# A change to a kernel

A Trainium2 kernel in raw Bass. Each change is traced through the code before it is run; then its result is given, and at the end why.

## The inputs

From the reference program:

~~~python
D_MODEL = 2048
BATCH = 1
SEQ = 256
DEPTH = 1
HEAD_DIM = 128
DIL_GROUPS = ((128, 1), (512, 4), (2048, 16))
HEADS_PER_DIL_GROUP = 4
N_HEADS_A = HEADS_PER_DIL_GROUP * len(DIL_GROUPS)
N_HEADS_B = 4
WIDTH_A = N_HEADS_A * HEAD_DIM
WIDTH_B = N_HEADS_B * HEAD_DIM
A_OUT = HEADS_PER_DIL_GROUP * HEAD_DIM
D_IN = 3 * WIDTH_A + 3 * WIDTH_B + 2 * D_MODEL
D_FF = 5632
CONV_WIDTH = 3
PLE_DIM = 256
BLOCK = 128
RMS_EPS = 1e-6
ALIBI_MAX = 8.0
DEPTH_2 = 2
CTX_LEN = 256
GRID_W = 64
EPS = 1e-6
POOL_WINDOWS = (2, 4, 8, 16)
POOL_W = D_MODEL // 2
POOL_GROUP = POOL_W // len(POOL_WINDOWS)
CONV_W = D_MODEL // 2
CONV_K = 3
EVEN_IN = 2 * POOL_W + 4 * CONV_W
HG_DK = 128
HG_HEADS = D_MODEL // HG_DK
HG_DV = D_MODEL // HG_HEADS
HG_K = HG_HEADS * HG_DK
HG_V = HG_HEADS * HG_DV
ODD_IN = 3 * HG_K + 2 * HG_V
CHUNK = 64
N_EVEN = (DEPTH_2 + 1) // 2
N_ODD = DEPTH_2 // 2
_drawn_inputs = setup_inputs
def setup_inputs(seed=0):
    out = dict(first_inputs(seed))
    for name, value in second_inputs(seed + 1).items():
        if name != "x":
            out[name + "_2"] = value
    return out
def setup_inputs(seed=0):
    import zlib
    import numpy as np
    out = dict(_drawn_inputs(seed))
    spreads = {}
    factors = {'conv_b': 6.645,
     'ctx_2': 4.322,
     'c_ctx_2': 5.385,
     'ada_b_2': 5.484,
     'post_g_2': 4.877,
     'ev_pool_scale_2': 5.483,
     'ev_conv_b_2': 33.071,
     'od_onorm_g_2': 7.424,
     'lb_logits_2': 4.428}
    for name, (base, spread) in spreads.items():
        noise = np.random.default_rng([zlib.crc32(name.encode()), seed]).standard_normal(out[name].shape)
        drawn = base * np.exp(spread * noise) if base else spread * noise
        out[name] = __import__('jax').numpy.asarray(drawn.astype(out[name].dtype))
    for name, factor in factors.items():
        out[name] = (out[name] * factor).astype(out[name].dtype)
    return out
~~~

## The kernel

This version passes the check below. Parts that the changes do not touch are left out, as marked.

~~~python
import numpy as np
import concourse.bass as bass
from concourse import mybir
F32 = mybir.dt.float32
F32R = mybir.dt.float32r
BF16 = mybir.dt.bfloat16
I32 = mybir.dt.int32
ALU = mybir.AluOpType
ACT = mybir.ActivationFunctionType
AX = mybir.AxisListType
D = 2048
T = 256
NT = D // 128
DFF = 5632
NF = DFF // 128
NUP = NF // 2
EPS = 1e-6
# ... lines 18 to 23 stand in the diff
    at = 0
    for name, n in (("g_mix_pre", 16), ("g_ffn_pre", 16),
                    ("pre0", 16), ("pre1", 16), ("post0", 16), ("post1", 16), ("pscale", 8),
# ... lines 27 to 40 left out
class Plan:
    def __init__(self):
        self.chunks, self.splits, self.by = [], [], {}
# ... lines 44 to 48 left out
        ch = Chunk()
        ch.src, ch.kt, ch.cols, ch.i = src, kt, cols, None
        ch.c, ch.rate = len(self.chunks), self.rate
        ch.slot, ch.landed = ch.c % RING, 16 * (ch.c // RING + 1)
        ch.wide = wide
        ch.muls, ch.sums, ch.outs, ch.turns, ch.loads = [], [], [], [], []
# ... lines 55 to 64 left out
        ch.n = self.products
# ... lines 66 to 70 left out
        G = Group()
        G.cols, G.K, G.kt, G.N, G.tm, G.raw, G.wide, G.first = cols, K, kt, N, tm, raw, wide, first
        G.j0, G.j1 = part or (0, K // kt)
# ... lines 74 to 81 left out
        G.freed, G.base = G.use + 1, 2 * G.s
        G.halves, G.early = range(0), ()
        G.chunks = []
# ... lines 85 to 87 left out
        G.done = G.chunks[-1].n
        self.by[name] = G
        return G
    def modulate(self, W):
        steps = [(l, pair, n) for l in range(2) for pair in range(6) for n in range(16)]
# ... lines 93 to 101 left out
        self.steps = steps
        due, at, m = 0.0, 2 * RING, 0
        for ch in self.chunks:
# ... lines 105 to 147 left out
        for half in range(2):
# ... lines 149 to 160 left out
        G = p.group(f"av{j}", W, 256 * j, 256, NT, 2 * T)
# ... lines 162 to 171 left out
        G = p.group(f"ev{g}", A["ev_w_out"], g * 512, 512, NT, 2 * T, tm=True)
        G.base = 4 * (1 - g % 2)
# ... lines 174 to 195 left out
    for ch in p.splits:
# ... lines 197 to 200 left out
        S = m.S
        self.blocks, self.parts = blocks, parts
        self.ss = m.SN[:, at:at + blocks * parts].rearrange("p (b j) -> p b j", b=blocks)
        self.rs = m.SN[:, at + blocks * parts:at + blocks * (parts + 1)]
        self.s_sq, self.s_sum = S(row + "_sq"), S(row + "_sum")
        self.s_root, self.s_rs = S(row + "_root"), S(row + "_rs")
        self.n_sq, self.n = m.norms.get(row, (0, 0))
        m.norms[row] = (self.n_sq + blocks * parts, self.n + 1)
class Split:
    def __init__(self, m, row, hi, lo, n):
        S = m.S
        self.hi, self.lo, self.n = hi, lo, n
        self.s_h, self.s_l = S(row + "_h"), S(row + "_l")
        self.n_l = m.rows.get(row, 0)
        m.rows[row] = self.n_l + n
class Turned(Split):
    def __init__(self, m, row, hi, lo, scaled, hn, t, both=None, third=7):
        super().__init__(m, row, hi, lo, NT)
        self.both = both
        S = m.S
        self.s_n, self.s_p, self.s_t = S(row + "_n"), S(row + "_p"), S(row + "_t")
        self.scaled, self.hn, self.t = scaled, hn, t
        self.third = third
        self.n_p, self.n_n = m.turns.get(row, (0, 0))
        m.turns[row] = (self.n_p + NT, self.n_n + 4 * scaled)
        self.n_t = m.whole.get(row, 0)
        m.whole[row] = self.n_t + (NT // 2 if t else 0)
    def bank(self, m, k):
        return m.PS[(4, 5, self.third)[k % 3]][:, 0:T]
def cut(t, a=None, b=None):
    if a is None:
        return lambda k: t[:, k, :]
    return lambda k: t[:, k, a:b]
class Memory:
    def __init__(self, nc, A):
        self.nc, self.A = nc, A
        self.sems, self.norms, self.rows, self.turns, self.whole = {}, {}, {}, {}, {}
        S = self.S = self.sem
        self.base = (nc.sbuf_base + 31) // 32 * 32
        self.plan = schedule(A)
        self.PS = [nc.alloc_psum_tensor(f"ps{i}", [128, 512], F32) for i in range(8)]
# ... lines 242 to 257 left out
        self.ones = self.sb("ones", [128, 128], F32, at)
        at += 0.5
        self.M = self.sb("M", [128, 2 * 2 * 48], F32, at)
        self.G = self.sb("G", [128, 128], F32, at + 0.75)
        self.Sv = self.sb("S", [128, 32], F32, at + 1.25)
# ... lines 263 to 268 left out
        self.raw_ada = [self.sb(f"raw_ada{i}", [128, 1024], F32, at + 4 * i) for i in range(ADA_SLOTS)]
# ... lines 270 to 274 left out
        self.H = self.sb("H", [128, 2, D], F32, at)
        F = self.F = at + 16
        self.ident = self.cst[:, 0:128]
        self.L = [self.vec[:, VEC["lb"]:VEC["lb"] + 96].rearrange("p (d i k) -> p d i k", d=2, i=3)[:, :, i, :]
                  for i in range(3)]
# ... lines 280 to 287 stand in the diff
        self.va = self.sb("va", [128, 2, 1536], F32, b + 24)
        self.qb = self.sb("qb", [128, 4, T], F32, b + 36)
        self.kb = self.sb("kb", [128, 4, T], F32, b + 40)
        self.vb = self.sb("vb", [128, 2, 512], F32, b + 44)
        b = F + 80
        self.gt = self.sb("gt", [128, 2, 2 * D], F32, b)
# ... lines 294 to 322 left out
        self.E = self.sb("E", [128, 2, D], F32, F + 96)
# ... lines 324 to 334 left out
        N = 2 * T
# ... lines 336 to 371 left out
        self.rst = self.cst[:, CB["rst"]:CB["rst"] + 512]
# ... lines 373 to 383 left out
    def sb(self, name, shape, dt, kb):
        return self.nc.alloc_sbuf_tensor_at(name, shape, dt, offset=self.base + int(round(kb * 1024)))
# ... lines 386 to 390 left out
    def v(self, name, k=0, n=1):
        a = VEC[name] + k
        return self.vec[:, a:a + n]
# ... lines 394 to 406 left out
class Engine:
    def __init__(self, m, e):
        self.m, self.S, self.e, self.plan = m, m.S, e, m.plan
        self.beside, self.serial, self.made = [], False, -1
# ... lines 411 to 414 left out
    def finish(self, *gens):
        for g in gens or list(self.beside):
            while g in self.beside:
                h = self.beside[0] if self.serial else g
                if next(h, "end") == "end":
                    self.beside.remove(h)
    def chunks(self, name, prep=None, ahead=0, upto=None):
        G = self.plan.by[name]
        for j, ch in enumerate(G.chunks[:upto]):
            if prep is not None:
                prep.upto(min((G.j0 + j + 1) * G.kt - 1 + ahead, G.K - 1))
            self.upto(ch.c)
            self.pump()
            if self.serial and G.N == 512:
                self.pump()
            self.modulate(ch)
        return G
    def upto(self, c):
        if c > self.made:
            self.made = c
            self.splits(c)
    def early(self, name):
        self.upto(self.plan.by[name].chunks[0].c)
    def modulate(self, ch):
        pass
# ... lines 440 to 447 stand in the diff
            if old.i is None:
                e.wait_ge(S("mm"), old.n)
            else:
# ... lines 451 to 460 stand in the diff
        e.wait_ge(S("res"), 8 * RESIDUAL["i"] + n + 1)
        e.dma_start(out[:, b, 512 * j:512 * j + 512], m.H[:, b, 512 * j:512 * j + 512]).then_inc(S("stored"), 16)
    e.wait_ge(S("stored"), 16 * 8)
class Pool(Engine):
    def splits(self, c):
        m, S, e = self.m, self.S, self.e
        for ch in self.plan.places.get(c, ()):
            if ch.lane == "pool":
                n = ch.kt * ch.cols
                e.wait_ge(S("hi"), ch.i + 1)
                e.tensor_tensor(m.wlo[ch.i % SPLIT][:, 0:n], m.raw[ch.slot][:, 0:n],
                                m.whi[ch.i % SPLIT][:, 0:n].bitcast(F32), ALU.subtract).then_inc(S("lo_pool"), 1)
def gpsimd(m, e):
    S, A, plan = m.S, m.A, m.plan
    P = Pool(m, e)
    G = plan.by["in11"]
    e.wait_ge(S(f"set{G.s}"), G.freed)
    e.dma_start(m.bias[:, :, :, :], A["bias"].rearrange("p (a b c) -> p a b c", a=3, b=2)).then_inc(S("ld_bias"), 16)
    e.wait_ge(S("mm"), plan.by["gate5"].done)
    for g in range(6, 8):
        G = P.chunks(f"gate{g}")
# ... lines 482 to 484 left out
    e.wait_ge(S("mm"), G.done)
    e.dma_start(m.gb_b[:, :], A["g_mix_post"].to_broadcast([128, D])).then_inc(S("ld_gb"), 16)
    for g in range(4):
        P.chunks(f"ba{g}")
        G = P.chunks(f"bb{g}")
        e.wait_ge(S(f"set{G.s}"), G.freed)
        e.tensor_tensor(m.mt1[:, :, :], m.mt1[:, :, :], m.mt2[:, :, :], ALU.add).then_inc(S("mix_sum"), 1)
    e.wait_ge(S("mm"), plan.by[f"up{2 * NUP - 1}"].done)
    e.dma_start(m.gb_c[:, :], A["g_ffn_post"].to_broadcast([128, D])).then_inc(S("ld_gb"), 16)
    e.wait_ge(S("pr_l"), NUP)
    e.dma_start(m.PF[:, :, :], A["pT"].rearrange("(k p) t -> p k t", p=128)).then_inc(S("ld_pf"), 16)
    G = plan.by["ple3"]
    e.wait_ge(S(f"set{G.s}"), G.freed)
    ctx = A["ctx"].rearrange("(b p) d -> p b d", p=128)
    e.dma_start(m.CX[:, :, :], ctx).then_inc(S("ld_cx"), 16)
    e.wait_ge(S("gt_c"), 1)
    e.dma_start(m.gains, m.GT[:, :]).then_inc(S("gt_st"), 16)
    e.wait_ge(S("mm"), plan.by["av0"].done)
    for j in range(4):
        if j > 0:
            e.wait_ge(S("pl_s"), j)
        e.dma_start(m.PC[:, :], A["poolc"][j:j + 1, :].to_broadcast([128, 2 * T])).then_inc(S("ld_pc"), 16)
    e.wait_ge(S("mm"), plan.by["ag3"].done)
    e.wait_ge(S("cc"), 8)
    e.dma_start(m.CX2[:, :, :], ctx).then_inc(S("ld_cx"), 16)
    e.wait_ge(S("mm"), plan.by["ev0"].done)
    e.wait_ge(S("ada_mul"), plan.steps[-1].count)
# ... lines 512 to 520 left out
class Operand:
    def __init__(self, hi, lo, sem, at, turn=None, both=None, begun=True):
        self.hi, self.lo, self.sem, self.at, self.seen, self.turn = hi, lo, sem, at, 0, turn
# ... lines 524 to 526 left out
    def begin(self):
        if self.turn is not None:
            for k in range(3):
                self.turn(k)
# ... lines 531 to 536 left out
def made(split):
    return Operand(split.hi, split.lo, split.s_l, lambda k: split.n_l + k + 1)
class Tensor(Engine):
# ... lines 540 to 542 left out
    def group(self, name, X, late=None, begun=True):
        m, S, e = self.m, self.S, self.e
        G = self.plan.by[name]
        width = G.cols if G.tm else G.N
        per = 512 // width
        count = G.N // 128 if G.tm else G.cols // 128
# ... lines 549 to 562 left out
        def products(j, ws, blocks, wait=True):
            for k in range(G.kt):
# ... lines 565 to 569 left out
                for t in range(1 if G.raw else 2 if G.wide else 3):
                    for i in blocks:
                        i, half = i if isinstance(i, tuple) else (i, None)
# ... lines 573 to 588 left out
                        mm = e.matmul(o, a, b, start=first and t == 0, stop=last, skip_group_check=True)
            return mm
        held = {}
        for j, ch in enumerate(G.chunks):
# ... lines 593 to 596 left out
            if j in G.halves:
                if not held:
                    for x in G.halves:
                        held[x] = weights(G.chunks[x])
                        mm = products(x, held[x], first, begun)
# ... lines 602 to 605 left out
                mm = products(j, held[j], second)
            else:
                self.pump()
                mm = products(j, weights(ch), blocks)
            mm.then_inc(S("mm"), 1)
            self.modulate(ch)
    def modulate(self, ch):
        m, S, e = self.m, self.S, self.e
        for l, pair, vectors, count in ch.sums:
# ... lines 615 to 617 left out
            e.wait_ge(S("ada_mul"), count)
            for i in range(2):
                for v in range(vectors):
                    r, at = 64 * i + 32 * v, 23 - 2 * (2 * pair + i) - v
                    mm = e.matmul(m.PS[6 + l][r:r + 24, :], m.one[:, at:at + 24], m.acc[v][:, 512 * i:512 * i + 512],
                                  start=pair == 0, stop=pair == 5, skip_group_check=True)
            mm.then_inc(S("ada_sum"), 1)
# ... lines 625 to 627 left out
        m, S, e = self.m, self.S, self.e
# ... lines 629 to 632 left out
    def turn(self, X, k, ready=None):
        m, S, e = self.m, self.S, self.e
# ... lines 635 to 639 left out
        if k < 3:
            if X.n_l:
                e.wait_ge(X.s_l, X.n_l)
        elif X.t is None:
            e.wait_ge(X.s_l, X.n_l + k - 2)
        elif k % 2:
            e.wait_ge(X.s_h, X.n_l + k - 2)
        else:
            e.wait_ge(X.s_t, X.n_t + (k - 3) // 2 + 1)
        for b in range(2):
            if X.scaled:
                src = X.hn[:, k // 4 % 2, b, 128 * (k % 4):128 * (k % 4) + 128]
            else:
                src = m.H[:, b, 128 * k:128 * k + 128]
            t = e.transpose(X.bank(m, k)[:, 128 * b:128 * b + 128], src, m.ident)
        t.then_inc(X.s_p, 1)
    def turned(self, X, begun=True):
        return Operand(X.hi, X.lo, X.s_l, lambda k: X.n_l + k + 1, lambda k: self.turn(X, k), X.both, begun)
    def mix(self, g):
        m, S, e = self.m, self.S, self.e
# ... lines 660 to 662 left out
        for i in range(4):
            for b in range(2):
                t = e.transpose(m.PS[4 + i // 2][:, 256 * (i % 2) + 128 * b:256 * (i % 2) + 128 * b + 128],
                                m.mt1[:, b, 128 * i:128 * i + 128], m.ident)
        t.then_inc(S("mix_t"), 1)
    def gains(self, l):
        m, S, e = self.m, self.S, self.e
        e.wait_ge(S("mods"), l + 1)
# ... lines 671 to 677 stand in the diff
            blocks = [(g, kb) for g in range(3) for kb in range(q + 1)]
            if 0 < n < 6:
                yield
            elif n == 0:
# ... lines 682 to 687 stand in the diff
                t = e.matmul(m.PS[4 + g // 2][:, (g % 2) * 256:(g % 2) * 256 + nk],
                             m.qa[:, 4 * g + h, q * 128:q * 128 + 128], m.ka[:, 4 * g + h, 0:nk],
                             start=True, stop=True, skip_group_check=True)
# ... lines 691 to 704 left out
            for i, (g, kb) in enumerate(blocks):
                c0 = (4 * g + h) * 128
                t = e.matmul(m.PS[5][:, 384:512], m.va[:, kb, c0:c0 + 128], m.PT[:, i * 128:i * 128 + 128],
                             start=i == 0, stop=i == len(blocks) - 1, skip_group_check=True)
            t.then_inc(S("aa_o"), 1)
            yield
    def attention_b(self):
# ... lines 712 to 722 stand in the diff
            e.matmul(B[:, 256:384], m.kb[:, h, 128:256], m.qb[:, h, 128:256], start=True, stop=True,
                     skip_group_check=True).then_inc(S("ab_s"), 1)
            for _ in range(5):
# ... lines 726 to 740 left out
    def direction(self, j, d):
        m, S, e = self.m, self.S, self.e
        n = 2 * j + d
        PS = m.PS
        if n == 15:
            steps = (6, 1, 1, 1, 2)
        else:
            steps = (9 if n else 10, 2 if d else 3, 2, 2, 3)
        first = d
        def turn(h):
# ... lines 751 to 759 left out
            e.transpose(PS[4][:, 256:384], m.KI[:, h, first * 128:first * 128 + 128], m.ident).then_inc(S("tr"), 1)
        def states(h):
# ... lines 762 to 764 left out
            e.wait_ge(S(f"set{G.s}"), G.freed)
# ... lines 766 to 806 left out
    def readout(self, j):
        m, S, e = self.m, self.S, self.e
        for _ in range(3 if j == 7 else 6):
# ... lines 810 to 812 left out
        for i in range(4):
            t = e.transpose(m.PS[4][:, 128 * i:128 * i + 128], m.OT[:, i, :], m.ident)
        t.then_inc(S("otr"), 1)
        yield
# ... lines 817 to 824 stand in the diff
    for g in range(8):
        P.group(f"gate{g}", X)
    P.finish()
    XA, XB = made(m.YA), made(m.YB)
# ... lines 829 to 837 left out
    P.beside = [mix()]
    X = Operand(cut(m.MIXh), cut(m.MIXl), S("mix_l"), lambda k: k // 2 + 1)
    for g in range(4):
        P.group(f"out{g}", X)
    X = P.turned(m.V)
    for g in range(2 * NUP):
        P.group(f"up{g}", X)
    X = Operand(cut(m.ACh), cut(m.ACl), S("pr_l"), lambda k: k // 2 + 1)
    for g in range(4):
        P.group(f"down{g}", X)
    X = Operand(cut(m.PF), None, S("ld_pf"), lambda k: 16)
# ... lines 849 to 851 left out
        for _ in range(9):
# ... lines 853 to 861 left out
    P.beside = [context()]
    e.wait_ge(S("ada_red"), 1)
    X = P.turned(m.XG)
# ... lines 865 to 867 left out
    e.wait_ge(m.XC.s_l, m.XC.n_l + NT)
    X0 = P.turned(m.X0, False)
    X = Operand(cut(m.HCh), cut(m.HCl), X0.sem, X0.at, X0.turn, None, False)
# ... lines 871 to 877 left out
    X = made(m.XO)
    for g in range(4):
        P.group(f"ev{g}", X)
    P.serial = True
    XQ = P.turned(m.X1)
    works, reads = [], []
    for j in range(8):
        P.group(f"q{j}", XQ)
        if j == 0:
            first = []
            def begin():
                for _ in range(4):
                    yield
                P.gains(1)
                yield
                yield
                yield
                first.append(P.turned(m.X1c))
                yield
# ... lines 897 to 917 left out
    X = Operand(cut(m.OH), cut(m.OL), S("ol"), lambda k: k // 2 + 1)
    for name in ("o0", "o1", "o0b", "o1b", "o2", "o3"):
        P.group(name, X, late=14)
class Halver:
    def __init__(self, X, high, low=None, start=None):
        self.X, self.high, self.low, self.start, self.at, self.begun = X, high, low, start, 0, 0
    def begin(self, k):
        while self.start is not None and self.begun <= min(k, self.X.n - 1):
            self.start(self.begun)
            self.begun += 1
    def upto(self, k):
        while self.at <= min(k, self.X.n - 1):
            self.begin(self.at + 4)
            (self.low or self.high)(self.at)
            self.at += 1
class Scalar(Engine):
    def __init__(self, m, e):
        super().__init__(m, e)
        self.squares, self.place, self.done = 0, [None, None], {}
    def splits(self, c):
        m, S, e = self.m, self.S, self.e
        for ch in self.plan.places.get(c, ()):
            n = ch.kt * ch.cols
            e.wait_ge(S(f"raw{ch.slot}"), ch.landed)
            if ch.i >= SPLIT:
                e.wait_ge(S("mm"), self.plan.splits[ch.i - SPLIT].n)
            e.activation(m.whi[ch.i % SPLIT][:, 0:n], m.raw[ch.slot][:, 0:n], ACT.Copy).then_inc(S("hi"), 1)
    def modulate(self, ch):
        m, S, e = self.m, self.S, self.e
        for l in ch.outs:
            e.wait_ge(S("ada_sum"), 6 * (l + 1))
            e.activation(m.R[l][:, :], m.PS[6 + l][:, :], ACT.Copy).then_inc(S("ada_R"), 1)
    def warm(self):
        self.e.activation(self.m.SM[:, 24:25], self.m.ones[:, 0:1], ACT.Sqrt)
    def square(self, nm, b, j, src, junk):
        e, x = self.e, self.squares % 2
        if self.place[x] is not None:
            e.wait_ge(*self.place[x])
        e.activation(junk[:, x, :], src, ACT.Square, accum_out=nm.ss[:, b, j:j + 1]).then_inc(nm.s_sq, 1)
        self.done[nm.s_sq.name] = self.done.get(nm.s_sq.name, 0) + 1
        self.place[x] = (nm.s_sq, self.done[nm.s_sq.name])
        self.squares += 1
    def root(self, nm):
        m, e = self.m, self.e
        e.wait_ge(nm.s_sum, nm.n + 1)
        e.activation(nm.rs, nm.rs, ACT.Sqrt, scale=1.0 / D, bias=m.eps).then_inc(nm.s_root, 1)
    def turned(self, X, coef, shift=None):
        m, e = self.m, self.e
        def high(k):
            e.wait_ge(X.s_p, X.n_p + k + 1)
            if shift is None:
                e.activation(X.hi(k), X.bank(m, k), ACT.Copy, scale=coef(k)).then_inc(X.s_h, 1)
            else:
                a = e.activation(X.hi(k), X.bank(m, k), ACT.Identity, scale=coef(k), bias=shift(k))
                if k % 2 == 0:
                    if X.n_l + k > 2:
                        e.wait_ge(X.s_l, X.n_l + k - 2)
                    a = e.activation(X.t[k % 3][:, :], X.bank(m, k), ACT.Identity, scale=coef(k), bias=shift(k))
                a.then_inc(X.s_h, 1)
        return Halver(X, high)
    def late(self, X, src, ready):
        e = self.e
        def high(k):
            for sem, n in ready(k):
                e.wait_ge(sem, n)
            e.activation(X.hi(k), src(k), ACT.Copy).then_inc(X.s_h, 1)
        return Halver(X, high)
    def bounds(self):
        m, S, e = self.m, self.S, self.e
        e.wait_ge(S("ld_vec"), 16)
        e.activation(m.Sv[:, :], m.v("c", 0, 32), ACT.Sigmoid).then_inc(S("c_sig"), 1)
        e.wait_ge(S("lb_sub"), 1)
        for i in range(3):
            a = e.activation(m.L[i], m.L[i], ACT.Exp)
        a.then_inc(S("lb_exp"), 1)
    def plain(self, G, dst, scale):
# ... lines 994 to 1000 stand in the diff
        e.wait_ge(S("mm"), G.done)
        blocks = [(nm, b) for nm in norms for b in range(nm.blocks)]
        for i, (nm, b) in enumerate(blocks):
            self.square(nm, b, g, m.PS[G.base + i][:, :], junk)
        for b in range(len(blocks) if g < 3 else 0):
            a = e.activation(Y[:, b, 512 * g:512 * g + 512], m.PS[G.base + b][:, :], ACT.Copy)
            a.then_inc(S("yc") if b < len(blocks) - 1 else S(f"set{G.s}"), 1)
    def again(self, nm, name, H, junk, n):
        S, e = self.S, self.e
# ... lines 1010 to 1012 left out
    def gains(self, l, GT):
        m, S, e = self.m, self.S, self.e
        e.wait_ge(S("gt"), l + 1)
        e.activation(GT[:, :], m.PS[(4, 6)[l]][:, 0:128], ACT.Copy).then_inc(S("gt_c"), 1)
    def attention_a(self):
        m, S, e = self.m, self.S, self.e
        st, Sx, PT = m.SM, m.Sx, m.PT
        for n in range(8):
# ... lines 1021 to 1029 left out
            e.activation(Sx[:, :, 0:nk], Sx[:, :, 0:nk], ACT.Exp, bias=st[:, 1:2],
                         accum_out=st[:, 2:3]).then_inc(S("aa_e"), 1)
# ... lines 1032 to 1046 left out
            e.activation(m.qa[:, h, q * 128:q * 128 + 128], m.PS[5][:, 384:512], ACT.Copy).then_inc(S("aa_y"), 1)
            yield
    def attention_b(self):
        m, S, e = self.m, self.S, self.e
        Z, E = m.Z, m.Eb
# ... lines 1052 to 1071 left out
        m, S, e = self.m, self.S, self.e
# ... lines 1073 to 1079 left out
    def direction(self, j, d):
        m, S, e = self.m, self.S, self.e
        n = 2 * j + d
        G = self.plan.by[f"zb{j}" if d else f"zf{j}"]
# ... lines 1084 to 1103 left out
        def turn(h):
            x = 2 * n + h
            e.wait_ge(S("tr"), x + 1)
            e.activation(m.hB[:, h, 0:384], m.PS[4][:, 0:384], ACT.Copy).then_inc(S("kdT"), 1)
# ... lines 1108 to 1115 left out
    def readout(self, j):
        m, S, e = self.m, self.S, self.e
# ... lines 1118 to 1131 left out
        for i in range(4):
            a = e.activation(m.OT[:, i, :], m.PS[7][:, 128 * i:128 * i + 128], ACT.Copy, scale=m.SM[:, 4 + i:5 + i])
        a.then_inc(S("ot"), 1)
        yield
        e.wait_ge(S("og"), j + 1)
        e.activation(m.OH[:, 2 * j:2 * j + 2, :], m.hG[:, :, :], ACT.Copy).then_inc(S("oh"), 1)
        yield
# ... lines 1139 to 1181 stand in the diff
        e.wait_ge(S("mix_t"), g + 1)
        for i in range(2):
            e.activation(m.MIXh[:, 4 * g + 2 * i:4 * g + 2 * i + 2, :], PS[4 + i][:, :],
                         ACT.Copy).then_inc(S("mix_h"), 1)
# ... lines 1186 to 1199 left out
    P.beside = [last()]
    for g in range(4):
        G = P.chunks(f"out{g}")
# ... lines 1203 to 1211 left out
    def shared(n, G):
        g, half = divmod(n, 2)
        buf = (m.cg, m.cv)[half]
        e.wait_ge(S(f"set{G.s}"), G.freed)
# ... lines 1216 to 1227 left out
        else:
            yield
            e.wait_ge(S("pr_m"), g + 1)
            e.activation(m.ACh[:, 2 * g:2 * g + 2, :], m.cv[:, :, :], ACT.Copy).then_inc(S("pr_h"), 1)
            yield
    for n in range(2 * NUP):
        G = P.chunks(f"up{n}", V, 1)
        P.early(f"up{n + 1}" if n + 1 < 2 * NUP else "down0")
        e.wait_ge(S("mm"), G.done)
# ... lines 1237 to 1242 left out
    for g in range(4):
        G = P.chunks(f"down{g}")
        if g == 0:
            P.finish()
            P.warm()
            e.wait_ge(S("pr_l"), NUP)
        P.rows(G, [m.nc_], g, m.Yd, m.jc)
# ... lines 1250 to 1256 stand in the diff
        yield
        e.wait_ge(S("ld_cx"), 16)
        for n in range(8):
            j, b = divmod(n, 2)
            P.square(m.ne, b, j, m.CX[:, b, 512 * j:512 * j + 512], m.jc)
# ... lines 1262 to 1275 left out
    def squares(g):
        for b in range(2):
            e.wait_ge(S("ple_h"), 2 * g + b + 1)
            P.square(m.nd, b, g, m.H[:, b, 512 * g:512 * g + 512], m.jc)
        yield
    P.beside = [context()]
    for g in range(4):
        G = P.chunks(f"pg{g}", XG, 2)
        e.wait_ge(S("mm"), G.done)
# ... lines 1285 to 1295 left out
    for _ in squares(3):
# ... lines 1297 to 1299 left out
    for j in range(4):
        G = P.chunks(f"av{j}", X0, 2)
        e.wait_ge(S("mm"), G.done)
# ... lines 1303 to 1312 left out
        G = P.chunks(f"bx{j}")
# ... lines 1314 to 1321 left out
        G = P.chunks(f"bc{j}")
# ... lines 1323 to 1342 left out
        G = P.chunks(f"ev{g}", XO, 3)
# ... lines 1344 to 1346 left out
    G = P.chunks("ev3", XO, 3, 6)
# ... lines 1348 to 1357 left out
    P.serial = True
# ... lines 1359 to 1362 left out
    for ch in G.chunks[6:]:
# ... lines 1364 to 1375 left out
        G = P.chunks(f"q{j}", X1, 2)
# ... lines 1377 to 1381 left out
        G = P.chunks(f"g{j}", X1, 2)
# ... lines 1383 to 1391 left out
        G = P.chunks(f"zb{j}" if d else f"zf{j}", X1c, 2)
# ... lines 1393 to 1407 left out
        G = P.chunks(f"v{j}", X1c, 2)
# ... lines 1409 to 1428 left out
        G = P.chunks(name)
# ... lines 1430 to 1435 left out
class Vector(Engine):
    n_yc = n_yg = n_pool = 0
    def splits(self, c):
        m, S, e = self.m, self.S, self.e
        for ch in self.plan.places.get(c, ()):
# ... lines 1441 to 1446 left out
        m, S, e = self.m, self.S, self.e
# ... lines 1448 to 1464 left out
        m, S, e = self.m, self.S, self.e
# ... lines 1466 to 1476 left out
    def pooling(self, j):
        m, S, e = self.m, self.S, self.e
        G = self.plan.by[f"av{j}"]
# ... lines 1480 to 1489 left out
        def columns(i):
            src, dst, k = (1 + i) % 2, i % 2, 1 << i
# ... lines 1492 to 1517 left out
        F, f = grid[1 + last], 8 - w // 2
# ... lines 1519 to 1537 left out
        m, S, e = self.m, self.S, self.e
# ... lines 1539 to 1550 left out
    def total(self, nm):
        e = self.e
        e.wait_ge(nm.s_sq, nm.n_sq + nm.blocks * nm.parts)
        e.tensor_reduce(nm.rs, nm.ss, AX.X, ALU.add).then_inc(nm.s_sum, 1)
    def invert(self, nm):
        e = self.e
        e.wait_ge(nm.s_root, nm.n + 1)
        e.reciprocal(nm.rs, nm.rs).then_inc(nm.s_rs, 1)
        e.wait_ge(nm.s_rs, nm.n + 1)
    def turned(self, X, src=None, rs=None, coef=None, shift=None):
        m, e = self.m, self.e
        def start(k):
            j = k // 4
            if k % 4:
                return
            if X.n_p + 4 * (j - 1) > 0:
                e.wait_ge(X.s_p, X.n_p + 4 * (j - 1))
            for b in range(2):
                t = e.tensor_scalar(X.hn[:, j % 2, b, :], src[:, b, 512 * j:512 * j + 512], rs[:, b:b + 1], None,
                                    ALU.mult)
            t.then_inc(X.s_n, 1)
        def low(k):
            e.wait_ge(X.s_h, X.n_l + k + 1)
            if X.t is not None and k % 2:
                e.tensor_scalar(X.t[k % 3][:, :], X.bank(m, k), coef(k), shift(k), ALU.mult,
                                ALU.add).then_inc(X.s_t, 1)
                e.wait_ge(X.s_t, X.n_t + k // 2 + 1)
            hi = X.hi(k).bitcast(F32)
            if X.t is not None:
                t = e.tensor_tensor(X.lo(k), X.t[k % 3][:, :], hi, ALU.subtract)
            elif coef is not None:
                t = e.scalar_tensor_tensor(X.lo(k), X.bank(m, k), coef(k), hi, ALU.mult, ALU.subtract)
            else:
                t = e.tensor_tensor(X.lo(k), X.bank(m, k), hi, ALU.subtract)
            t.then_inc(X.s_l, 1)
        return Halver(X, None, low=low, start=start if X.scaled else None)
    def gain(self, G, g, Y, gb, blocks):
        S, e = self.S, self.e
# ... lines 1589 to 1598 left out
        m, S, e = self.m, self.S, self.e
# ... lines 1600 to 1606 left out
        self.freed = (S(f"set{G.s}"), G.freed)
    def late(self, X, src):
        e = self.e
        def low(k):
            e.wait_ge(X.s_h, X.n_l + k + 1)
            e.tensor_tensor(X.lo(k), src(k), X.hi(k).bitcast(F32), ALU.subtract).then_inc(X.s_l, 1)
        return Halver(X, None, low=low)
    def residual(self, name, Y, H, rs, n):
        S, e = self.S, self.e
# ... lines 1616 to 1619 left out
    def bounds(self):
        m, S, e = self.m, self.S, self.e
        x = m.SM[:, 32:64].rearrange("p (d k) -> p d k", d=2)
        lb = m.LB[:, 0:32].rearrange("p (d k) -> p d k", d=2)
        om = m.LB[:, 32:64].rearrange("p (d k) -> p d k", d=2)
        L = m.L
        e.wait_ge(S("ld_vec"), 16)
        e.wait_ge(S("c_sig"), 1)
        e.tensor_tensor(m.Sv[:, :], m.Sv[:, :], m.v("c", 0, 32), ALU.mult).then_inc(S("c_silu"), 1)
        e.memset(m.one[:, :], 0.0).then_inc(S("init"), 1)
        e.wait_ge(S("init"), 4)
        e.memset(m.one[:, 23:24], 1.0).then_inc(S("init"), 1)
        e.tensor_tensor(x, L[0], L[1], ALU.max).then_inc(S("lb_max"), 1)
        e.wait_ge(S("lb_max"), 1)
        e.tensor_tensor(x, x, L[2], ALU.max).then_inc(S("lb_max"), 1)
        e.wait_ge(S("lb_max"), 2)
        for i in range(3):
            t = e.tensor_tensor(L[i], L[i], x, ALU.subtract)
        t.then_inc(S("lb_sub"), 1)
        e.wait_ge(S("lb_exp"), 1)
        e.tensor_tensor(lb, L[0], L[1], ALU.add).then_inc(S("lb_add"), 1)
        e.wait_ge(S("lb_add"), 1)
        e.tensor_tensor(x, lb, L[2], ALU.add).then_inc(S("lb_add"), 1)
        e.wait_ge(S("lb_add"), 2)
        e.reciprocal(x, x).then_inc(S("lb_add"), 1)
        e.wait_ge(S("lb_add"), 3)
        e.tensor_tensor(lb, lb, x, ALU.mult).then_inc(S("lb_add"), 1)
        e.wait_ge(S("lb_add"), 4)
        e.tensor_scalar(om, lb, -1.0, 1.0, ALU.mult, ALU.add).then_inc(S("lb"), 1)
    def attention_a(self):
        m, S, e = self.m, self.S, self.e
        st, Sx = m.SM, m.Sx
# ... lines 1652 to 1685 left out
    def attention_b(self):
        m, S, e = self.m, self.S, self.e
        Z, E, R = m.Z, m.Eb, m.Rb
# ... lines 1689 to 1715 left out
    def direction(self, j, d):
        m, S, e = self.m, self.S, self.e
        n = 2 * j + d
        A, B, C = m.hA, m.hB, m.hC
# ... lines 1720 to 1725 left out
        for h in range(2):
            e.wait_ge(S("ln"), 2 * n + h + 1)
            lat, ctx = (slice(T - 1, None, -1), slice(T, 2 * T)) if d else (slice(0, T), slice(2 * T - 1, T - 1, -1))
# ... lines 1729 to 1751 left out
        G = self.plan.by[f"q{j}"]
# ... lines 1753 to 1757 left out
        def states(h):
# ... lines 1759 to 1764 left out
            ctx, step = m.DEC[:, 2 * h + d:2 * h + d + 1], m.DEC[:, 2 * h + 1 - d:2 * h + 2 - d]
            e.tensor_scalar(m.ST[:, h, 0, :], m.ds(h, 0), ctx, None, ALU.mult).then_inc(S("stp"), 1)
# ... lines 1767 to 1782 left out
    def readout(self, j):
# ... lines 1784 to 1793 left out
        e.wait_ge(S(f"set{G.s}"), G.freed)
# ... lines 1795 to 1799 left out
        e.tensor_tensor(m.OL[:, 2 * j:2 * j + 2, :], m.hG[:, :, :], m.OH[:, 2 * j:2 * j + 2, :].bitcast(F32),
                        ALU.subtract).then_inc(S("ol"), 1)
        yield
def vector(m, e):
    S, plan, PS = m.S, m.plan, m.PS
    P = Vector(m, e)
    e.memset(m.ones[:, :], 1.0).then_inc(S("init"), 1)
    e.memset(m.SM[:, 25:26], EPS).then_inc(S("init"), 1)
# ... lines 1808 to 1825 stand in the diff
        G = P.chunks(f"gate{g}")
    P.finish()
    P.late(m.YA, cut(m.qa)).upto(3)
    e.wait_ge(S("mm"), G.done)
    P.late(m.YB, cut(m.qb)).upto(3)
    def mix(g):
        for i in range(2):
            n = 2 * g + i
            e.wait_ge(S("mix_h"), n + 1)
            e.tensor_tensor(m.MIXl[:, 2 * n:2 * n + 2, :], PS[4 + i][:, :],
                            m.MIXh[:, 2 * n:2 * n + 2, :].bitcast(F32), ALU.subtract).then_inc(S("mix_l"), 1)
# ... lines 1837 to 1841 left out
    for g in range(4):
        G = P.chunks(f"ba{g}")
        e.wait_ge(S("mm"), G.done)
# ... lines 1845 to 1852 left out
        G2 = P.chunks(f"bb{g}")
        e.wait_ge(S("mm"), G2.done)
# ... lines 1855 to 1857 left out
        t.then_inc(S(f"set{G2.s}"), 1)
# ... lines 1859 to 1866 left out
    def residuals(name, Y, H, rs):
        e.wait_ge(S("yg"), P.n_yg)
        e.wait_ge(*P.freed)
# ... lines 1870 to 1879 left out
    def shared(n):
        g, half = divmod(n, 2)
# ... lines 1882 to 2102 left out
def build(nc, A):
    m = Memory(nc, A)
    with nc.Block() as block:
        @block.sync
        def _(e):
            sync(m, e)
        @block.scalar
        def _(e):
            scalar(m, e)
        @block.vector
        def _(e):
            vector(m, e)
        @block.tensor
        def _(e):
            tensor(m, e)
        @block.gpsimd
        def _(e):
            gpsimd(m, e)
def constants():
# ... lines 2122 to 2142 left out
    def count(n, w):
# ... lines 2144 to 2150 left out
def kernel(**inputs):
# ... lines 2152 to 2157 left out
    lb = a["lb_logits_2"].reshape(2 * 3 * 16, 128).T
    cc = np.stack([a["c_2"][0].reshape(16, 128), a["c_ctx_2"].reshape(16, 128)], axis=1).reshape(32, 128).T
    parts = [col(a["g_mix_pre"][0]), col(a["g_ffn_pre"][0]),
             col(a["pre_g_2"][0]), col(a["pre_g_2"][1]), col(a["post_g_2"][0]), col(a["post_g_2"][1]),
# ... lines 2162 to 2168 stand in the diff
        "w_up": a["w_up"][0], "w_down": a["w_down"][0], "w_ple_in": a["w_ple_in"][0],
        "w_ple_gate": a["w_ple_gate"][0], "ada_w": a["ada_w_2"], "ev_w_in": a["ev_w_in_2"][0],
        "ev_pool_w": a["ev_pool_w_2"][0], "ev_w_out": a["ev_w_out_2"][0], "od_w_in": a["od_w_in_2"][0],
# ... lines 2172 to 2176 left out
    A = {n: nc.dram_tensor(f"in_{n}", v.shape, mybir.dt.from_np(v.dtype), kind="ExternalInput").ap()
         for n, v in arrays.items()}
    A["out"] = nc.dram_tensor("out_0", (T, D), F32, kind="ExternalOutput").ap()
# ... lines 2180 to 2182 left out
~~~

## The check

Each version is built for the chip and then run in the instruction-level simulator with its race detector on. The run must end, and the outputs must be finite and agree with the reference within bounds. A version can fail by a data race, a semaphore race, a deadlock, NaN or inf, wrong values, a read of memory that it has not written, or a refusal by the build. The simulator fills memory that was never written with NaN and refuses most reads of bytes that still belong to an earlier tile.

## Change 1, to the kernel above

~~~diff
--- before.py
+++ after.py
@@ -18,6 +18,8 @@
 QS = 1.0 / float(np.sqrt(128.0))
 RING, SPLIT, AHEAD = 5, 4, 3
 ADA_SLOTS, ADA_GAP = 2, 4
+H_AT = (4, 5, 6, 7)
+XT_PARTS = ((0, 2), (2, 4), (4, 8), (8, 16))
 RESIDUAL = {"b": 0, "c": 1, "f": 2, "fc": 3, "i": 4}
 VEC = {}
 def _place():
@@ -280,8 +282,11 @@
         self.R = [self.sb("R0", [128, 512], F32, F + 30), self.R1]
         Uh, Ul = self.halves("U", NT, T, F)
         self.na = Norm(self, "norm", 0, 2, 4)
-        self.ja = self.sb("ja", [128, 2, 512], BF16, F + 88)
-        self.U = Turned(self, "half", cut(Uh), cut(Ul), True, self.sb("hna", [128, 2, 2, 512], F32, F + 80), None)
+        self.xt = self.sb("xt", [128, NT, T], F32, F + 80)
+        self.rsd = self.sb("rsd", [128, 2, 128], F32, F + 96)
+        self.rsb = self.sb("rsb", [128, T], F32, F + 97)
+        self.ja = self.sb("ja", [128, 2, 512], BF16, F + 98)
+        self.U = Split(self, "half", cut(Uh), cut(Ul), NT)
         b = F + 32
         self.qa = self.sb("qa", [128, 12, T], F32, b)
         self.ka = self.sb("ka", [128, 12, T], F32, b + 12)
@@ -440,8 +445,6 @@
 def sync(m, e):
     S, plan = m.S, m.plan
     x = m.A["x"].rearrange("(b p) d -> p b d", p=128)
-    for j in range(4):
-        e.dma_start(m.H[:, :, 512 * j:512 * j + 512], x[:, :, 512 * j:512 * j + 512]).then_inc(S(f"x{j}"), 16)
     for ch in plan.chunks:
         if ch.c >= RING:
             old = plan.chunks[ch.c - RING]
@@ -451,10 +454,13 @@
                 e.wait_ge(S("lo_" + old.lane), old.n_lo)
         dst = m.raw[ch.slot][:, 0:ch.kt * ch.cols].rearrange("p (k c) -> p k c", k=ch.kt)
         e.dma_start(dst, ch.src).then_inc(S(f"raw{ch.slot}"), 16)
-        for x in ch.loads:
-            if x.i >= ADA_SLOTS:
-                e.wait_ge(S("ada_mul"), plan.steps[x.i - ADA_SLOTS].count)
-            e.dma_start(m.raw_ada[x.slot][:, :], x.src).then_inc(S(f"raw_ada{x.slot}"), 16)
+        if ch.c in H_AT:
+            j = H_AT.index(ch.c)
+            e.dma_start(m.H[:, :, 512 * j:512 * j + 512], x[:, :, 512 * j:512 * j + 512]).then_inc(S(f"x{j}"), 16)
+        for st in ch.loads:
+            if st.i >= ADA_SLOTS:
+                e.wait_ge(S("ada_mul"), plan.steps[st.i - ADA_SLOTS].count)
+            e.dma_start(m.raw_ada[st.slot][:, :], st.src).then_inc(S(f"raw_ada{st.slot}"), 16)
     out = m.A["out"].rearrange("(b p) d -> p b d", p=128)
     for n in range(8):
         j, b = divmod(n, 2)
@@ -671,7 +677,7 @@
         e.transpose(m.PS[(4, 6)[l]][:, 0:128], m.G[:, :], m.ident).then_inc(S("gt"), 1)
     def attention_a(self):
         m, S, e = self.m, self.S, self.e
-        G = self.plan.by["in11"]
+        G, G2 = self.plan.by["in11"], self.plan.by["in10"]
         for n in range(8):
             h, q = divmod(n, 2)
             nk = 128 * (q + 1)
@@ -682,6 +688,7 @@
                 yield
                 yield
             e.wait_ge(S(f"set{G.s}"), G.freed)
+            e.wait_ge(S(f"set{G2.s}"), G2.freed)
             if n:
                 e.wait_ge(S("aa_y"), n)
             for g in range(3):
@@ -712,11 +719,12 @@
         m, S, e = self.m, self.S, self.e
         tri = m.cst[:, CB["tri"]:CB["tri"] + 128]
         B = m.PS[7]
-        G = self.plan.by["in11"]
+        G, G2 = self.plan.by["in11"], self.plan.by["in10"]
         for h in range(4):
             for _ in range(2 + (h > 0)):
                 yield
             e.wait_ge(S(f"set{G.s}"), G.freed)
+            e.wait_ge(S(f"set{G2.s}"), G2.freed)
             if h:
                 e.wait_ge(S("ab_y"), h)
             e.matmul(B[:, 0:256], m.kb[:, h, 0:128], m.qb[:, h, :], start=True, stop=True, skip_group_check=True)
@@ -817,8 +825,17 @@
 def tensor(m, e):
     S, plan = m.S, m.plan
     P = Tensor(m, e)
-    e.wait_ge(S("ld_cst"), 16)
-    X = P.turned(m.U)
+    X = made(m.U)
+    def scales():
+        for _ in range(12):
+            yield
+        e.wait_ge(S("ld_cst"), 16)
+        e.wait_ge(S("rsd"), 1)
+        for b in range(2):
+            t = e.transpose(m.PS[4][:, 128 * b:128 * b + 128], m.rsd[:, b, :], m.ident)
+        t.then_inc(S("rst"), 1)
+        yield
+    P.beside = [scales()]
     for g in range(12):
         P.group(f"in{g}", X)
     P.beside = [P.attention_a(), P.attention_b()]
@@ -994,7 +1011,7 @@
         m, S, e = self.m, self.S, self.e
         e.wait_ge(S("mm"), G.done)
         for i in range(2):
-            a = e.activation(dst(i), m.PS[G.base + i][:, :], ACT.Copy, scale=scale)
+            a = e.activation(dst(i), m.PS[G.base + i][:, :], ACT.Copy, scale=scale(i))
         a.then_inc(S(f"set{G.s}"), 1)
     def rows(self, G, norms, g, Y, junk):
         m, S, e = self.m, self.S, self.e
@@ -1139,43 +1156,53 @@
 def scalar(m, e):
     S, plan, PS = m.S, m.plan, m.PS
     P = Scalar(m, e)
+    e.dma_start(m.xt[:, 0:2, :], m.A["xt"][:, 0:2, :]).then_inc(S("xt0"), 16)
     e.dma_start(m.vec[:, :], m.A["vec"]).then_inc(S("ld_vec"), 16)
+    for i, (k0, k1) in enumerate(XT_PARTS):
+        if i:
+            e.dma_start(m.xt[:, k0:k1, :], m.A["xt"][:, k0:k1, :]).then_inc(S(f"xt{i}"), 16)
     e.dma_start(m.cst[:, :], m.A["cst"][:, 0:NCB]).then_inc(S("ld_cst"), 16)
-    e.wait_ge(S("init"), 2)
-    P.warm()
-    for n in range(8):
-        j, b = divmod(n, 2)
-        e.wait_ge(S(f"x{j}"), 16)
-        P.square(m.na, b, j, m.H[:, b, 512 * j:512 * j + 512], m.ja)
-    P.root(m.na)
+    e.wait_ge(S("ld_vec"), 16)
+    def high(k):
+        for i, (k0, k1) in enumerate(XT_PARTS):
+            if k == k0:
+                e.wait_ge(S(f"xt{i}"), 16)
+        e.activation(m.U.hi(k), m.xt[:, k, :], ACT.Copy, scale=m.v("g_mix_pre", k)).then_inc(m.U.s_h, 1)
+    U = Halver(m.U, high)
+    U.upto(0)
     P.splits(-1)
-    e.wait_ge(S("ld_vec"), 16)
-    U = P.turned(m.U, lambda k: m.v("g_mix_pre", k))
-    def into(t, a):
-        return lambda i: t[:, a + 2 * i:a + 2 * i + 2, :]
+    def squares():
+        for _ in range(5):
+            yield
+        for j in range(4):
+            e.wait_ge(S(f"x{j}"), 16)
+            for b in range(2):
+                P.square(m.na, b, j, m.H[:, b, 512 * j:512 * j + 512], m.ja)
+            yield
+        yield
+        P.warm()
+        P.root(m.na)
+        yield
+    P.beside = [squares()]
+    rs = lambda i: m.na.rs[:, i:i + 1]
     for g in range(12):
         G = P.chunks(f"in{g}", U, 3)
         if g == 0:
             P.bounds()
-        if g < 3:
-            P.plain(G, into(m.qa, 4 * g), QS)
-        elif g < 6:
-            P.plain(G, into(m.ka, 4 * (g - 3)), 1.0)
-        elif g < 9:
-            P.plain(G, lambda i, g=g: m.va[:, i, (g - 6) * 512:(g - 5) * 512], 1.0)
-        elif g == 9:
-            P.plain(G, into(m.qb, 0), QS)
-        elif g == 10:
-            P.plain(G, into(m.kb, 0), 1.0)
-        else:
-            P.plain(G, lambda i: m.vb[:, i, :], 1.0)
+        if g == 1:
+            P.finish()
+            e.wait_ge(m.na.s_rs, 1)
+        if g in (6, 7, 8):
+            P.plain(G, lambda i, g=g: m.va[:, i, (g - 6) * 512:(g - 5) * 512], rs)
+        elif g == 11:
+            P.plain(G, lambda i: m.vb[:, i, :], rs)
     P.beside = [P.attention_a(), P.attention_b()]
     for g in range(8):
         G = P.chunks(f"gate{g}")
         if g == 7:
             P.finish()
             P.late(m.YA, cut(m.qa), lambda k: [(S("aa_y"), 8)]).upto(3)
-        P.plain(G, lambda b, g=g: m.gt[:, b, 512 * g:512 * g + 512], 1.0)
+        P.plain(G, lambda b, g=g: m.gt[:, b, 512 * g:512 * g + 512], rs)
     P.late(m.YB, cut(m.qb), lambda k: [(S("ab_y"), 4)]).upto(3)
     e.wait_ge(S(f"set{G.s}"), G.freed)
     def mix(g):
@@ -1250,7 +1277,7 @@
     P.root(m.nc_)
     XG = P.turned(m.XG, lambda k: 1.0)
     for g in range(4):
-        P.plain(P.chunks(f"ple{g}"), lambda i, g=g: m.E[:, i, 512 * g:512 * g + 512], 1.0)
+        P.plain(P.chunks(f"ple{g}"), lambda i, g=g: m.E[:, i, 512 * g:512 * g + 512], lambda i: 1.0)
     XC = P.turned(m.XC, lambda k: m.coef(0, 0, 1, k), lambda k: m.shift(0, 1, k))
     def context():
         yield
@@ -1808,18 +1835,56 @@
     e.memset(m.G[:, :], 0.0).then_inc(S("init"), 1)
     for i in (6, 7):
         e.memset(PS[i][:, :], 0.0).then_inc(S("bankz"), 1)
-    for i in range(4):
-        e.wait_ge(S(f"x{i}"), 16)
-    P.total(m.na)
-    P.invert(m.na)
-    U = P.turned(m.U, m.H, m.na.rs, lambda k: m.v("g_mix_pre", k))
-    U.begin(4)
+    e.wait_ge(S("ld_vec"), 16)
+    def low(k):
+        e.wait_ge(m.U.s_h, m.U.n_l + k + 1)
+        for i, (k0, k1) in enumerate(XT_PARTS):
+            if k == k0:
+                e.wait_ge(S(f"xt{i}"), 16)
+        e.scalar_tensor_tensor(m.U.lo(k), m.xt[:, k, :], m.v("g_mix_pre", k), m.U.hi(k).bitcast(F32), ALU.mult,
+                               ALU.subtract).then_inc(m.U.s_l, 1)
+    U = Halver(m.U, None, low=low)
+    U.upto(0)
     P.splits(-1)
-    e.wait_ge(S("ld_vec"), 16)
+    def scaled(G, dst, scale):
+        e.wait_ge(S("mm"), G.done)
+        for i in range(2):
+            t = e.scalar_tensor_tensor(dst[:, 2 * i:2 * i + 2, :],
+                                       PS[G.base + i][:, :].rearrange("p (c t) -> p c t", c=2), scale,
+                                       m.rsb[:, :].unsqueeze(1).to_broadcast([128, 2, T]), ALU.mult, ALU.mult)
+        t.then_inc(S(f"set{G.s}"), 1)
+    def scales():
+        for _ in range(10):
+            yield
+        P.total(m.na)
+        P.invert(m.na)
+        for b in range(2):
+            t = e.tensor_scalar(m.rsd[:, b, :], m.ones[:, :], m.na.rs[:, b:b + 1], None, ALU.mult)
+        t.then_inc(S("rsd"), 1)
+        yield
+        yield
+        yield
+        e.wait_ge(S("rst"), 1)
+        e.tensor_copy(m.rsb[:, :], PS[4][:, 0:T]).then_inc(S("rsb"), 1)
+        e.wait_ge(S("rsb"), 1)
+        scaled(plan.by["in0"], m.qa[:, 0:4, :], QS)
+        yield
+    P.beside = [scales()]
     for g in range(12):
-        P.chunks(f"in{g}", U, 3)
+        G = P.chunks(f"in{g}", U, 3)
         if g == 0:
             P.bounds()
+            continue
+        if g == 1:
+            P.finish()
+        if g < 3:
+            scaled(G, m.qa[:, 4 * g:4 * g + 4, :], QS)
+        elif g < 6:
+            scaled(G, m.ka[:, 4 * (g - 3):4 * (g - 2), :], 1.0)
+        elif g == 9:
+            scaled(G, m.qb, QS)
+        elif g == 10:
+            scaled(G, m.kb, 1.0)
     e.wait_ge(S("ld_cst"), 16)
     P.beside = [P.attention_a(), P.attention_b()]
     for g in range(8):
@@ -2162,7 +2227,7 @@
              col(a["ev_pool_scale_2"][0]), col(a["ev_conv_w_2"][0]), col(a["ev_conv_b_2"][0]),
              col(a["conv_w"][0]), col(a["conv_b"][0]), col(a["od_onorm_g_2"][0]), lb, col(a["ada_b_2"]), cc]
     arrays = {
-        "x": a["x"][0], "ctx": a["ctx_2"][0], "pT": a["p"][0, 0].T,
+        "x": a["x"][0], "xt": a["x"][0].T.reshape(NT, 128, T).transpose(1, 0, 2), "ctx": a["ctx_2"][0], "pT": a["p"][0, 0].T,
         "g_mix_post": a["g_mix_post"], "g_ffn_post": a["g_ffn_post"],
         "vec": np.concatenate(parts, axis=1),
         "w_in": a["w_in"][0], "w_ba": a["w_branch_a"][0], "w_bb": a["w_branch_b"][0], "w_out": a["w_out"][0],
~~~

### Trace

1. Hunks in order.
   - Constants: `H_AT`, `XT_PARTS`.
   - Memory: `hna` goes; `xt` (F+80, 16 KiB), `rsd` (F+96), `rsb` (F+97), `ja` (F+98) come; `m.U` becomes a `Split`.
   - sync: the `m.H` loads follow chunks 4 to 7; the inner loop variable is `st`.
   - Tensor attention: extra wait on the set of `in10`.
   - tensor(): U transposes go; `scales()` transposes `rsd` into PS[4] and increments `rst`.
   - `plain`: `scale(i)`.
   - scalar(): four `xt` DMAs, `hi` from `xt`, `squares()` as a side generator, `plain` only for in6-8, in11, gates and ple.
   - vector(): `lo` from `xt`, `scaled`, `scales()`; in0-5, in9, in10 evacuated here.
   - Host: array `xt`.

2. Bytes. `xt` is 16*256*4 = 16 KiB, ending at F+96. `rsd` is 1 KiB, `rsb` 1 KiB, `ja` 2*512*2 = 2 KiB, ending at F+100. `vb` starts at F+32+44 = F+76 and ends at F+80, so no overlap there. `gt` (32 KiB, F+80 to F+112) covers all four. gate0 writes `gt[:, 1, 0:512]`, which is F+96 to F+98, exactly `rsd` and `rsb`. Can that ACT write meet Vector's last read of `rsb`, for in10?

3. `plain` waits `mm >= gate0.done`. Each set here has two banks from `G.base = 2*G.s`, and the groups alternate between the two sets, so in10 and gate0 share one. Vector is strict FIFO and the increment sits on its second instruction, so `mm` implies the `rsb` reads ended. `xt` readers precede `s_l`, hence `mm`. `rsd` is read by PE before `rst`. `ja` is last written before `s_sq`, seen through `s_rs` on ACT. The overlay closes.

4. The set counters now rise from Vector and ACT. Can two engines' increments meet one wait? in6 (ACT) is multiplied only after in4's (Vector) increment on set 0, and ACT waits `mm`; the increments of a set are therefore chained one by one.

5. Chunk count. `P.chunks("ev3", XO, 3, 6)` followed by `G.chunks[6:]` shows more than six chunks over 16 k-tiles; eight with kt=2 fits. pump's body is unprinted; taken as one step per chunk.
   - ACT `squares`: pumps 1-5 idle, pumps 6-9 square j=0..3, pump 10 idle, pump 11 warm and root.
   - Vector `scales`: pump 11 total, invert, `rsd`; pumps 12 and 13 idle; pump 14 waits `rst`, copies, runs `scaled(in0)`.
   - Tensor: pump 13 transposes.

6. Deadlock? ACT's pump 11 is at chunk 10; with a lead of 3 its split there waits for `mm` of chunk 9, which needs neither `rsd` nor any freed set (in1 is the first use of its set). Vector's `total` needs 8 squares from ACT pump 9. `x3` is issued after chunk 7, whose slot waits only for chunk 2's lo. Then root, invert, `rsd`. Tensor at chunk 12 waits `rsd`, already made. Vector at chunk 13 needs hi of 16, which needs `mm` of chunk 12, after Tensor's transposes; then `rst` holds. in0's `mm` was done at chunk 7. Tensor's in2 at chunk 16 waits for that release. No cycle; the finishes at g==1 have nothing blocked behind them.

7. A later trip: Vector at the end of in2 waits `mm` of chunk 23, for which all hi and lo up to that chunk were issued already. Set 1 for in3 was released after in1. At in10 the same shape holds, and gate0 waits for it. Last trip: gate7 reads `na.rs`; the next norm comes after the outs.

8. Removed waits. ACT's `init >= 2` before `warm`: by pump 11 ACT has passed `bounds`, whose `lb_sub` follows Vector's `wait_ge(S("init"), 4)`; root also has `s_sum`. Vector's own read of `ones` for `rsd` needs more than queue order, since the Trainium skill says DRAIN does not make a same-engine read-after-write safe; that `init >= 4` wait in Vector's `bounds`, run after in0, closes it. Vector's removed `x{i}` waits: `s_sq` carries H's arrival transitively. Tensor's `ld_cst` moved ahead of its first identity use.

9. PS[4]: after Vector's copy into `rsb`, attention_a overwrites it. Its new `wait_ge(S(f"set{G2.s}"), G2.freed)` follows the copy on Vector. qa, ka, qb, kb come from Vector no later than in10, covered by that wait; va and vb come from ACT, covered by in11. Without that new line the scores would race; it is present in both generators.

10. Values. `rsd[p, b, :] = rs[p, b]`; transposed, every row holds rs over tokens, column 128b+p, matching `(b p)`. The multiply commutes with the projection, since rs is per token and `g_mix_pre` per k-row. Token-major blocks use `rs(i)` as a per-partition scale. Host `xt[p,k,t] = x[t,128k+p]`, as `v("g_mix_pre", k)` expects. Gates also used U, and gate `plain` now carries `rs`.

11. Operands. `scaled` has one PSUM input, one SBUF input with a stride-0 middle dim, output in SBUF, shapes [128,2,256] throughout: legal, and only one tensor is in PSUM. `scale=` as a [128,1] AP with Copy already appears in `turned`. `unsqueeze` on an AP has no printed use; no line shows it missing.

12. Counters. `rows["half"]` still rises by 16; `turns["half"]` no longer does, so a later Turned of that row starts at n_p=0, consistent with U no longer incrementing `half_p`. Both printed kinds of `plain` caller pass a callable; calls in omitted lines are unseen.

13. Weighed: no fault follows. The riskiest new access is gate0's write over `rsb`, closed by `t.then_inc(S(f"set{G.s}"), 1)` in `scaled`; next is the Vector/Tensor handshake on `rst`, which runs through. Residual risk lies in unprinted chunk counts and callers. The forecast is a pass.

Verdict before the run: it passes the check (chance of passing: 80 in 100).

### Result

The version passed the check. It also gave the right result on a Trainium2 chip.

## Why change 1 passed

A near version deadlocked:

~~~text
DeadlockException: Deadlock detected!
simulate(): machine quiescent with 46 timeline(s) still parked — deadlock:
  core 0 I-11894: parked on SemWait { wait: SyncWait { sync_type: semaphore, id: 119, ant_name: Some("lo_dve"), wait_mode: sem_ge_imm, wait_value: Some(15), wait_reg: None }, receive_overhead_ns: 29 }
  core 0 I-11911:
~~~

From that version to this one:

~~~diff
--- before.py
+++ after.py
@@ -1163,6 +1163,4 @@
             e.dma_start(m.xt[:, k0:k1, :], m.A["xt"][:, k0:k1, :]).then_inc(S(f"xt{i}"), 16)
     e.dma_start(m.cst[:, :], m.A["cst"][:, 0:NCB]).then_inc(S("ld_cst"), 16)
-    e.wait_ge(S("init"), 2)
-    P.warm()
     e.wait_ge(S("ld_vec"), 16)
     def high(k):
@@ -1183,7 +1181,6 @@
             yield
         yield
+        P.warm()
         P.root(m.na)
-        yield
-        P.bounds()
         yield
     P.beside = [squares()]
@@ -1191,4 +1188,6 @@
     for g in range(12):
         G = P.chunks(f"in{g}", U, 3)
+        if g == 0:
+            P.bounds()
         if g == 1:
             P.finish()
@@ -1875,8 +1874,8 @@
         G = P.chunks(f"in{g}", U, 3)
         if g == 0:
+            P.bounds()
             continue
         if g == 1:
             P.finish()
-            P.bounds()
         if g < 3:
             scaled(G, m.qa[:, 4 * g:4 * g + 4, :], QS)
~~~

The easiest place to break is the handshake inside the two `bounds()` bodies. Scalar raises `c_sig`, then parks on `e.wait_ge(S("lb_sub"), 1)`; Vector parks on `c_sig` and then raises `lb_sub`. Each queue is FIFO, so both must reach the call without either needing later work of the other. Here both call it under `if g == 0:`, straight after the same `P.chunks("in0", U, 3)`, so everything each needs by then is already issued.

The near version had Scalar call `P.bounds()` inside `squares()`, one step after `P.root(m.na)`, that is in the twelfth pump if a chunk pumps once. Vector called it only after all chunks of `in1` and `P.finish()`. Scalar therefore parks on `lb_sub` with later weight splits unissued. Vector gets no further than chunk 10 of `in1`, where it waits for `c_silu`, which its own later `bounds()` raises, so `lb_sub` never rises; it would also need those splits' `hi` before it can finish `in1`. Vector's own wait on `hi` is not printed, but Pool's `splits` shows the same wait. The `lo` subtractions stop.

The message names a park on `lo_dve` at 15. It names no engine, and the part shown does not reach a park on `lb_sub`. Sync waiting to reuse a ring slot through `e.wait_ge(S("lo_" + old.lane), old.n_lo)` would fit, as would Tensor waiting for its weights; either is a victim of Vector's stop. The rule, an in-order queue stopped on a semaphore whose raiser waits for that queue, comes from the code and the skill page's strict FIFO.

The trace in hindsight. The forecast was right. Step 6 decided it by walking the waits on the squares, `x3`, `rsd`, `rst`, the splits and `mm`. It never tested the `c_sig` and `lb_sub` exchange of `bounds`, nor Vector's wait for `c_silu` in `in1`, where the near version's Vector stuck; step 8 uses `bounds` only for the `init` wait. One claim goes too far: step 9 says that the scores would race without the new wait. By the set reuse that step 3 assumes, in11's products already wait for in9's release on Vector, which follows the `rsb` copy and all of `qa` and `ka`. Tensor also passes gate0's wait for in10's release before either generator leaves its first yields, so the new line looks like a second guard. Steps 5 and 6 rest on unprinted `pump` and `places`, and step 3 on an unprinted set assignment. The result does not show the chunk counts or the callers left open in step 13, only that they do no harm in this run; it also shows that `unsqueeze` from step 11 is accepted. No version without step 9's new wait is run.

To carry over. When a change moves steps into per-engine side generators, check every two-way handshake for the point in each engine's chunk order where it is entered: neither side may still owe the other work from before the partner's call.
